# A change to a kernel

A Trainium2 kernel in raw Bass. Each change is traced through the code before it is run; then its result is given, and at the end why.

## The inputs

From the reference program:

~~~python
D_MODEL = 1024
BATCH = 1
SEQ = 512
DEPTH = 2
N_MIXERS = 2
PLE_DIM = 256
ATT_HEADS = 16
ATT_HEAD_DIM = 64
ATT_WIDTH = ATT_HEADS * ATT_HEAD_DIM
QUERY_BLOCK = 128
REC_HEADS = 8
REC_KEY_DIM = 128
REC_VAL_DIM = 128
REC_WIDTH = REC_HEADS * REC_KEY_DIM
REC_VWIDTH = REC_HEADS * REC_VAL_DIM
CHUNK = 64
N_ATT_LAYERS = (DEPTH + 1) // 2
N_REC_LAYERS = DEPTH // 2
EPS = 1e-6
DEPTH_2 = 1
HEAD_DIM = 64
N_HEADS_A = 8
N_HEADS_B = 8
WIDTH_A = N_HEADS_A * HEAD_DIM
WIDTH_B = N_HEADS_B * HEAD_DIM
ROPE_DIM = HEAD_DIM // 4
ROPE_THETA = 500000.0
IDX_HEADS = 8
IDX_DIM = 64
TOPK_MAX = 256
BLOCK_Q = 128
D_FF = 4 * D_MODEL
IN_SPLITS = (WIDTH_A, WIDTH_A, WIDTH_A,
             WIDTH_B, WIDTH_B, WIDTH_B,
             IDX_HEADS * IDX_DIM, IDX_DIM,
             IDX_HEADS,
             D_MODEL, D_MODEL)
IN_COLS = sum(IN_SPLITS)
_drawn_inputs = setup_inputs
def setup_inputs(seed=0):
    out = dict(first_inputs(seed))
    for name, value in second_inputs(seed + 1).items():
        if name != "x":
            out[name + "_2"] = value
    return out
def setup_inputs(seed=0):
    import zlib
    import numpy as np
    out = dict(_drawn_inputs(seed))
    spreads = {}
    factors = {'b_ada_2': 4.807, 'g_post_mix_2': 3.677, 'g_pre_ffn_2': 3.712, 'g_post_ffn_2': 3.82}
    for name, (base, spread) in spreads.items():
        noise = np.random.default_rng([zlib.crc32(name.encode()), seed]).standard_normal(out[name].shape)
        drawn = base * np.exp(spread * noise) if base else spread * noise
        out[name] = __import__('jax').numpy.asarray(drawn.astype(out[name].dtype))
    for name, factor in factors.items():
        out[name] = (out[name] * factor).astype(out[name].dtype)
    return out
~~~

## The kernel

This version passes the check below. Parts that the changes do not touch are left out, as marked.

~~~python
from contextlib import ExitStack
import numpy as np
import concourse.bass as bass
from concourse import mybir
P = 128
T = 512
TT = T // P
D = 1024
KT = D // P
G = 512
HD = 64
NEG = -3.0e38
# ... lines 13 to 40 left out
MID_T = (4, 6, 12, 14)
def out_stages(l, extra):
    return [(f"outa{l}", "DDDD", 2, 0, 0), (f"pt{l}", "DD", 0, 0, 0), *extra, (f"outb{l}", "DDDD", 2, 0, 0),
            (f"mid{l}", MID, 2, 0, 0), (f"pg{l}", "A" * 7, 4, 8, 0)]
STAGES = [
    ("tv0", "AAAA", 2, 0, 0), ("v0", "AAAA", 2, 0, 0), ("fl0", "A", 0, 0, 0), ("q0", "A" * 8, 4, 0, 0), ("ka0", "AAAA", 2, 0, 0),
    ("ada_r", "A", 0, 0, 0), ("kb0", "AAAA", 2, 0, 0), ("ada_c", "A", 0, 0, 0), ("g0", "", 4, 0, 0),
    *out_stages(0, []),
    ("tv1", TV, 2, 0, 0), ("v1", "AAAA", 2, 0, 0), ("fq1", "A" * 16, 8, 8, 0), ("ada_l", "D", 0, 0, 0), ("g1", "", 4, 0, 0),
# ... lines 50 to 57 stand in the diff
for _name, _who, *_use in STAGES:
    BASE[_name] = tuple(_at)
    WHO += _who
    _at = [a + b for a, b in zip(_at, [len(_who), *_use])]
CHUNKS = _at[1]
def turned_rows(t):
    return BASE["outb2"][0] + 3 if t == 0 else BASE["norm3"][0] + 2 * (t - 1)
# ... lines 65 to 70 stand in the diff
    return BASE[f"tv{l + 1}"][0] + TV_G if m == 7 else BASE[f"pg{l}"][0] + m
def rows_of_steps(t):
    return 8 * (t // 3) + ATT_COUNT[t % 3]
def tiles_behind(dense, t):
    return sum(dense[:t + 2]) // KT
class Chain:
    def __init__(self, eng, sem):
        self.eng, self.sem, self.n = eng, sem, 0
    def mark(self, ins):
        self.n += 1
        ins.then_inc(self.sem, 1)
    def wait(self):
        self.eng.wait_ge(self.sem, self.n)
    def after(self, ins):
        self.mark(ins)
        self.wait()
def build(nc, a):
    ctx = ExitStack()
    with ctx:
# ... lines 90 to 96 left out
        at = {x: slots_at + 4 * 4096 * j for j, x in enumerate("ABCD")}
        slot = {x: slots[:, 4096 * j:4096 * j + 4096] for j, x in enumerate("ABCD")}
        feat = {x: slot[x][:, :].rearrange("p (k t) -> p k t", k=KT) for x in "ABCD"}
        tok = {x: slot[x][:, :].rearrange("p (t d) -> p t d", t=TT) for x in "ABCD"}
        xh, xl = sb("xh", [P, KT, T], F32R), sb("xl", [P, KT, T], F32R)
        y_at = nc.sbuf_base
        yh = sb("yh", [P, KT, T], F32R)
        yl_at = nc.sbuf_base
        yl = sb("yl", [P, KT, T], F32R)
        wk = nc.alloc_sbuf_tensor_at("work_hi", [P, KT, T], F32, offset=y_at)
        wl = nc.alloc_sbuf_tensor_at("work_lo", [P, KT, T], F32, offset=yl_at)
        raw, wh, wlo = [], [], []
        for s in range(SLOTS):
            raw_at = nc.sbuf_base
            raw.append(sb(f"w_raw{s}", [P, 4, G]))
            wlo.append(nc.alloc_sbuf_tensor_at(f"w_lo{s}", [P, 4, G], F32R, offset=raw_at))
            wh.append(sb(f"w_hi{s}", [P, 4, G], F32R))
# ... lines 114 to 119 stand in the diff
        grow = sb("gain_row", [P, D])
        mask_at = nc.sbuf_base
        mask = sb("causal_mask", [P, T])
        ident = sb("ident", [P, P])
        small = sb("small_columns", [P, P + KT])
        gain0 = small[:, P:P + KT]
        modc, c_col = small[:, 0:48], small[:, 48:56]
        g_mix, g_post_mix, g_ffn, g_post_ffn = (small[:, 56 + 8 * j:64 + 8 * j] for j in range(4))
        lb_in = small[:, 88:104].rearrange("p (l k) -> p l k", l=2)
# ... lines 129 to 150 left out
        ada_acc = [wl[:, j, :] for j in range(4, 8)] + [ev[:, j, :] for j in range(4)] + [wl[:, j, :] for j in range(4, 8)]
        ada_rows = ada_acc[0]
        msum = stat2[:, 0:32]
        tok_p = slot["C"][:, 0:1024].rearrange("p (t d) -> p t d", t=TT)
        junk = [slot["C"][:, 2048 + D * j:3072 + D * j] for j in range(2)]
        mod_rows = slot["C"][0:48, 1024:1152]
        p_h = nc.alloc_sbuf_tensor_at("p_hi", [P, 2, T], F32R, offset=at["D"])
        p_l = nc.alloc_sbuf_tensor_at("p_lo", [P, 2, T], F32R, offset=at["D"] + 4096)
        g_row, s_row = slot["B"][:, 0:D], slot["B"][:, D:2 * D]
        g_row3, s_row3 = slot["A"][:, 0:D], slot["A"][:, D:2 * D]
        wfl = slot["B"][:, 3 * D:4 * D].rearrange("p (k n) -> p k n", k=KT)
# ... lines 162 to 167 stand in the diff
        def stk_rest(t):
            return stk_home[t % 2] if t else stk_turned
        isc = slot["A"][:, 2048:3328]
        level = ev[:, 0, 0:192].rearrange("p (l s) -> p l s", l=6).bitcast(I32)
        r_sc = [wk[:, 4 + e, :] for e in range(2)]
        def gate1(tile):
            return wk[:, 6 + tile, :] if tile < 2 else feat["A"][:, tile - 2, :]
        r_f2 = wk[:, 0:4, :].rearrange("p a (b c) -> p (a b) c", b=2)
        r_tree = wl[:, 0:4, :].rearrange("p a (b c) -> p (a b) c", b=2)
        r_kt = [wl[:, 4 + e, 0:384] for e in range(2)]
        r_st = [[wl[:, 4 + e, 384:512]] + [wl[:, 6, (2 * e + j) * P:(2 * e + j + 1) * P] for j in range(2)] for e in range(2)]
# ... lines 179 to 186 left out
        ps = ctx.enter_context(nc.psum_tensor("banks", [P, 8, 512], F32))
        w_landed = [sem(f"w_landed{s}") for s in range(SLOTS)]
        w_split, w_ready, w_free = sem("w_split"), sem("w_ready"), sem("w_free")
        bank_full, free = sem("bank_full"), {"A": sem("free_act"), "D": sem("free_dve")}
        ev_free, hi_done = sem("ev_free"), sem("hi_done")
        const_in, late_in = sem("const_in"), sem("late_in")
        dve_self, act_self = sem("dve_self"), sem("act_self")
        stored = sem("stored")
        S = {}
        def sg(name):
            if name not in S:
                S[name] = sem(name)
            return S[name]
        def emptied(n):
            return free[WHO[n]], WHO[:n + 1].count(WHO[n])
        def cols(w, c0, n=G, k0=0, kn=4):
            return w[k0 * P:(k0 + kn) * P, c0:c0 + n].rearrange("(k p) n -> p k n", p=P)
# ... lines 204 to 207 left out
        wff1, wff2 = a["w_ff1_2"][0], a["w_ff2_2"][0]
# ... lines 209 to 214 left out
        def by_bank(c, n):
            released[c] = (bank_full, n + 1)
# ... lines 217 to 254 left out
        for g in range(4):
            by_bank(BASE["merge2"][1] + g, BASE["merge2"][0] + 4 * g + 3)
        by_groups("outa2", 1)
        by_count(BASE["outb2"][1])
        by_bank(BASE["outb2"][1] + 1, out_bank(2, 3))
        by_count(BASE["norm3"][1])
        by_bank(BASE["norm3"][1] + 1, BASE["norm3"][0] + 9)
        n, c = BASE["ffn"][0], BASE["ffn"][1]
# ... lines 263 to 272 stand in the diff
        @block.sync
        def _(sp):
            count = [0]
            def slot_of():
                c = count[0]
                if c >= SLOTS:
                    sp.wait_ge(*released[c - SLOTS])
                count[0] += 1
                return c % SLOTS
            def load(src, kn=4):
                s = slot_of()
                sp.dma_start(raw[s][:, 0:kn, :], src).then_inc(w_landed[s], 16)
# ... lines 285 to 288 left out
            def load_beside(w, c0):
                for t in range(4):
                    s = slot_of()
                    sp.dma_start(beside_r[s], cols(w, c0 + t * 256, 256, kn=KT)).then_inc(w_landed[s], 16)
# ... lines 293 to 296 left out
            def load_ada(c):
                if c >= 3:
                    sp.wait_ge(sg("ada_used"), c - 2)
                sp.dma_start(ada_w[c % 3], cols(wada, c // 2 * G, k0=4 * (c % 2))).then_inc(sg(f"ada_landed{c % 3}"), 16)
            first = [2 * D, 2 * D + G, 0, G, D, D + G]
            for k in range(2):
                sp.dma_start(x_cols[:, k, :], a["c_x_cols"][k * P:k * P + P, :]).then_inc(sg(f"first_in{k}"), 16)
                s = slot_of() if k == 0 else 0
                sp.dma_start(raw[0][:, k, :], win0[k * P:k * P + P, first[0]:first[0] + G]).then_inc(sg(f"first_in{k}"), 16)
            for j in range(1, 4):
# ... lines 307 to 309 left out
                sp.dma_start(raw[s][:, 2 * (j % 2):2 * (j % 2) + 2, :], cols(win0, first[0], k0=2 * j, kn=2))\
                  .then_inc(w_landed[s] if j % 2 else sg(f"first_in{j + 1}"), 16)
            n_ada = 0
            for adas in (0, 0, 3, 0, 0, 2, 3, 3, 1, 3):
# ... lines 314 to 317 left out
                if count[0] == 3:
                    sp.dma_start(h[:, :, :], a["x"][0].rearrange("(t p) d -> p t d", p=P)).then_inc(sg("x_in"), 16)
# ... lines 320 to 324 left out
            sp.wait_ge(bank_full, BASE["outb0"][0] + 4)
# ... lines 326 to 341 left out
            for g in (2, 6, 5, 0, 1, 3, 4):
                load_groups(win2, 1, g * G)
            load_beside(win2, 3656)
            load_beside(win2, 4680)
            for n in range(2):
                load(cols(a["w_up_a_2"][0], n * G))
                load(cols(a["w_up_b_2"][0], n * G))
            load_groups(wout2, 2)
            for i in range(9):
# ... lines 351 to 357 stand in the diff
            for t in range(TT):
                sp.wait_ge(sg("final"), t + 1)
                sp.dma_start(a["out"][0][t * P:t * P + P, :], h[:, t, :]).then_inc(stored, 16)
# ... lines 361 to 367 stand in the diff
                        pool.wait_ge(sg("first_hi"), 2 * (4 * c + k) + 2)
                        pool.tensor_tensor(wlo[s][:, k, :], raw[s][:, k, :], wh[s][:, k, :].bitcast(F32), ALU.subtract).then_inc(sg("v_lo"), 1)
                    continue
                if c == BASE["norm3"][1] + 1:
                    for k in range(4):
                        pool.wait_ge(sg("n3_hi"), k + 1)
                        ins = pool.tensor_tensor(wlo[s][:, k, :], raw[s][:, k, :], wh[s][:, k, :].bitcast(F32), ALU.subtract)
                    ins.then_inc(w_ready, 1)
                    continue
                pool.wait_ge(w_split, c - 1)
                if 2 <= c - BASE["g1"][1] < 5:
                    pool.wait_ge(sg("kd_ready"), 2 * (c - BASE["g1"][1]))
# ... lines 380 to 385 stand in the diff
                if n >= 8:
                    pe.wait_ge(*emptied(n - 8))
            def bank(n):
                return ps[:, n % 8, :]
            def three(out, s, k, act_h, act_l, ak, m, feature_major, start, stop):
                cut = slice(m * P, m * P + P)
                if feature_major:
                    w_h, w_l, x_h, x_l = wh[s][:, k, cut], wlo[s][:, k, cut], act_h[:, ak, :], act_l[:, ak, :]
                    pe.matmul(out, w_h, x_h, start=start, stop=False)
                    pe.matmul(out, w_h, x_l, start=False, stop=False)
                    return pe.matmul(out, w_l, x_h, start=False, stop=stop)
                w_h, w_l, x_h, x_l = wh[s][:, k, :], wlo[s][:, k, :], act_h[:, ak, cut], act_l[:, ak, cut]
# ... lines 398 to 406 stand in the diff
                            if tile_ready:
                                pe.wait_ge(*tile_ready(m))
                        for k in range(kn):
                            if ready and m == 0:
                                pe.wait_ge(ready[0], ready[1] + 4 * ch + k + 1)
                            mm = three(bank(n + m), (c + ch) % SLOTS, k, act_h, act_l, a0 + 4 * ch + k, m,
                                       feature_major, ch == 0 and k == 0, ch == chunks - 1 and k == kn - 1)
                        if ch == chunks - 1:
                            mm.then_inc(bank_full, 1)
                        elif m == 3:
                            mm.then_inc(w_free, 1)
                        if between:
                            between(ch, m)
            def group_by_halves(n, c, act_h, act_l, tile_ready=None, last=None, ahead_of_last=None):
                for half in range(2):
                    for ch in range(2):
                        if half == 0:
                            pe.wait_ge(w_ready, c + (ch - 1))
                        for m in (2 * half, 2 * half + 1):
# ... lines 426 to 428 left out
                            if ch == 0:
                                wait_bank(at_bank)
                                if tile_ready:
                                    pe.wait_ge(*tile_ready(m))
# ... lines 433 to 435 left out
                            if ch == 1:
                                mm.then_inc(bank_full, 1)
# ... lines 438 to 443 left out
            def turn(n, t, src, ready):
                pe.wait_ge(*ready)
                for b in range(2):
# ... lines 447 to 450 left out
                    tr.then_inc(bank_full, 1)
# ... lines 452 to 454 left out
            def norm_and_values(name, ready):
                n0, c, _, _ = BASE[name]
# ... lines 457 to 462 left out
                for ch in range(2):
                    for m in range(2):
                        if m == 0:
                            pe.wait_ge(w_ready, c + (ch - 1))
                        if ch == 0:
                            pe.wait_ge(*emptied(n0 + TV_T[m] + 1))
                            wait_bank(n0 + TV_V[m])
                        if (ch, m) == (1, 1):
                            part(1, 1, 0, 1)
                            turn(n0 + TV_T[2], 2, tok["D"], (ready, 3))
                            part(1, 1, 1, 3).then_inc(bank_full, 1)
                        elif ch == 1:
                            part(m, ch).then_inc(bank_full, 1)
# ... lines 476 to 478 left out
                for m in range(2, 4):
                    pe.wait_ge(*emptied(n0 + TV_T[m] + 1))
# ... lines 481 to 484 left out
                    part(m, 1).then_inc(bank_full, 1)
            def beside(x, tile, k):
                c = BASE[x][1] + tile // 2
                cut = slice(tile % 2 * P, tile % 2 * P + P)
                if k == 0:
                    pe.wait_ge(sg(x + "_free"), tile + 1)
                    pe.wait_ge(w_ready, c - 1)
                w_h, w_l = beside_h[c % SLOTS][:, k, cut], beside_l[c % SLOTS][:, k, cut]
# ... lines 493 to 497 left out
            def all_banks_free(name):
                for n in range(BASE[name][0] - 8, BASE[name][0]):
                    pe.wait_ge(*emptied(n))
            def attention(x, pairs, bias, side, dense, probs, turned, q_of, k_of, v_of, ahead=None):
# ... lines 502 to 527 left out
                def sums(t):
# ... lines 529 to 617 left out
            def out_and_ple(l):
                groups(f"outa{l}", 1, False, act_h=yh, act_l=yl, ready=(sg("rec_split" if l else "fox_split"), 0),
                       tile_ready=None if l else lambda m: (sg("fox_out"), 8 if m == 3 else 7),
                       between=last_pair_turned if l else None)
# ... lines 622 to 636 left out
                n0, c0, _, _ = BASE[f"mid{l}"]
# ... lines 638 to 676 left out
            for i in range(4):
# ... lines 678 to 713 left out
                for e in range(2):
                    v0 = (2 * i + e) * P
                    pe.wait_ge(sg("kd_copied"), 2 * i + (e + 1))
                    for j in range(TT - 1):
                        cut = slice(j * P, j * P + P)
                        mm = pe.matmul(ps[:, 5 + e, cut], r_kt[e][:, cut], tok["D"][:, j, v0:v0 + P], start=True, stop=True)
                    mm.then_inc(sg("state_add"), 1)
                for e in range(2):
# ... lines 722 to 724 left out
                    for j in range(TT):
                        cut = slice(j * P, j * P + P)
# ... lines 727 to 735 left out
            def permuted(n, m, matrix, src):
                pe.wait_ge(*emptied(m))
                wait_bank(n)
                pe.matmul(bank(n), matrix, src, start=True, stop=True).then_inc(bank_full, 1)
            n, c, _, _ = BASE["qi2"]
# ... lines 741 to 747 left out
            mm.then_inc(bank_full, 1)
# ... lines 749 to 756 left out
            mm.then_inc(bank_full, 1)
            permuted(n + 10, n + 2, perm, ev[:, 2, :])
            permuted(n + 11, n + 3, perm, ev[:, 3, :])
            n, c, _, _ = BASE["vb2"]
            for m in range(TT):
                wait_bank(n)
                for ch in range(2):
                    if m == 0:
                        pe.wait_ge(w_ready, c + (ch - 1))
# ... lines 766 to 769 left out
                mm.then_inc(bank_full, 1)
                pe.wait_ge(sg("roped"), 1)
                pe.wait_ge(ev_free, BASE["qi2"][2] + 5 + m)
                for q in range(1, TT):
# ... lines 774 to 776 left out
                    for e in range(2):
                        hs = slice(HD * e, HD * e + HD)
                        pe.matmul(bank(n + 2 * q + e - 1)[:, 0:kw], feat["A"][hs, m, q * P:q * P + P], ki_raw[hs, 0:kw],
                                  start=True, stop=True).then_inc(bank_full, 1)
# ... lines 781 to 835 left out
            n0, c0, _, _ = BASE["merge2"]
# ... lines 837 to 841 left out
            groups("outa2", 1, False, ready=(sg("merged"), 0))
# ... lines 843 to 845 left out
            n0, c, _, _ = BASE["norm3"]
            turn_rows(1)
            def half_of(half, m, ch):
                cut, s, w = slice(2 * half * P, 2 * half * P + 2 * P), (c + ch) % SLOTS, slice(m * P, m * P + P)
# ... lines 850 to 855 left out
            pe.wait_ge(*emptied(turned_rows(1) + 1))
            for ch in range(2):
                pe.wait_ge(w_ready, c + (ch - 1))
# ... lines 859 to 861 left out
                        turn_rows(2 + m // 2)
            pe.wait_ge(*emptied(turned_rows(3) + 1))
            for ch in range(2):
                for m in range(4):
                    mm = half_of(1, m, ch)
                    if ch == 1:
                        mm.then_inc(bank_full, 1)
                    elif m == 3:
# ... lines 870 to 884 stand in the diff
            highs = [0]
            def high(c):
                assert c == highs[0], (c, highs[0])
                highs[0] += 1
                s = c % SLOTS
                act.wait_ge(w_landed[s], 16 * (c // SLOTS + 1))
                kn = rows_of_chunk(c)
                act.activation(wh[s][:, 0:kn, :], raw[s][:, 0:kn, :], ACT.Copy).then_inc(w_split, 1)
            def high_after(name, d=0):
                high(BASE[name][1] + d + 2)
            def empty(n, dst, func=ACT.Copy, **kw):
                act.wait_ge(bank_full, n + 1)
                act.activation(dst, ps[:, n % 8, :], func, **kw).then_inc(free["A"], 1)
            def empty_to_ev(n, u, func=ACT.Copy, **kw):
                act.wait_ge(ev_free, u + 1)
                empty(n, ev[:, u % 4, :], func, **kw)
            squares = []
            def square(name, src, total, to=None):
# ... lines 903 to 906 left out
                act.activation(to, src, ACT.Square, scale=1.0 / 32.0, accum_out=total).then_inc(sg(name + "_squared"), 1)
# ... lines 908 to 911 left out
            def root(name, dst, x, bias):
                act.wait_ge(*squares[-1])
                act.activation(dst, x, ACT.Sqrt, bias=bias).then_inc(sg(name + "_root"), 1)
            def square_of_bank(name, n, total):
                act.wait_ge(bank_full, n + 1)
                square(name, ps[:, n % 8, :], total)
            def turned(name, n, t):
                for b in range(2):
                    act.wait_ge(bank_full, n + b + 1)
                    act.activation(xh[:, 4 * b:4 * b + 4, t * P:t * P + P], ps[:, (n + b) % 8, :].rearrange("p (k c) -> p k c", k=4),
                                   ACT.Copy).then_inc(sg(name + "_hi"), 1)
# ... lines 923 to 943 left out
            def out_and_ple(l):
# ... lines 945 to 957 left out
                for k in range(2):
                    act.wait_ge(bank_full, n + k + 1)
                    act.activation(p_h[:, k, :], ps[:, (n + k) % 8, :], ACT.Copy).then_inc(sg(f"pt{l}_hi"), 1)
                if l == 1:
                    n = BASE["modt"][0]
                    act.wait_ge(bank_full, n + 1)
                    act.activation(mod_rows, ps[0:48, n % 8, 0:P], ACT.Copy).then_inc(free["A"], 1)
                    act.wait_ge(*emptied(n))
# ... lines 966 to 988 left out
                n0, _, u0, _ = BASE[f"pg{l}"]
# ... lines 990 to 1055 left out
                g, th = feat["A"][:, tile, :], feat["B"][:, tile, :]
# ... lines 1057 to 1116 left out
            n0, _, u0, _ = BASE["fq1"]
# ... lines 1118 to 1132 left out
            def far(i, e, s):
                w = 1 << s - 1
                act.wait_ge(sg("lev_used"), 16 * i + (2 * s + e + 1))
                for b in range(0, P, 2 * w):
                    ins = act.activation(chunked(r_sc[e], slice(b, b + w), b + w, w), chunked(ps[:, e, 0:TT * w], slice(b, b + w), 0, w), ACT.Copy)
                ins.then_inc(sg("far_kept"), 1)
            act.wait_ge(sg("r_cleared"), 1)
            for i in range(4):
                beside("g1", 2 * i, gate1(2 * i))
                for e in range(2):
                    act.wait_ge(sg("lev_kept"), 12 * i + (e + 11))
                    for b in range(0, P, 32):
                        ins = act.activation(chunked(r_sc[e], slice(b, b + 32), b, 32), chunked(r_near[e], slice(b, b + 32), 0, 32), ACT.Copy)
# ... lines 1146 to 1167 left out
                for e in range(2):
                    for j in range(TT):
                        ins = act.activation(tok["D"][:, j, (2 * i + e) * P:(2 * i + e + 1) * P], ps[:, 3 + e, j * P:j * P + P],
# ... lines 1171 to 1205 left out
            n, _, u, _ = BASE["qi2"]
# ... lines 1207 to 1214 left out
            for m in range(TT):
# ... lines 1216 to 1218 left out
                for j in range(6):
# ... lines 1220 to 1222 left out
                    act.wait_ge(bank_full, n + 7 * m + j + 2)
                    kw = (j // 2 + 2) * P
                    act.activation(idx_r[b % 4][:, 0:kw], ps[:, (n + 7 * m + j + 1) % 8, 0:kw], ACT.Relu).then_inc(free["A"], 1)
# ... lines 1226 to 1229 left out
            act.wait_ge(ev_free, BASE["qka2"][2] + 4)
# ... lines 1231 to 1248 left out
            act.sem_inc(sg("ga2_free"), 1)
            act.preload_act_table_set("natural_log_exp_and_others")
            def stick_sigmoid(t, of_z):
                w = STK_COLS[t % 3]
                dst = stk_att[t % 3] if of_z else stk_rest(t)
# ... lines 1254 to 1263 left out
            act.sem_inc(sg("gb2_free"), 1)
# ... lines 1265 to 1273 left out
            for t in range(STK_STEPS):
# ... lines 1275 to 1282 left out
                act.activation(stk_turned[:, :, 0:w], ps[:, 4:6, 0:w], ACT.Copy).then_inc(sg("stk_moved"), 1)
# ... lines 1284 to 1293 left out
            n0, _, u0, _ = BASE["merge2"]
# ... lines 1295 to 1315 left out
            add_eps("outa2", stat[:, 0:4])
# ... lines 1317 to 1321 left out
            def high_by_tiles(k0):
                c = BASE["norm3"][1] + 1
                s = c % SLOTS
                if k0 == 0:
                    act.wait_ge(w_landed[s], 16 * (c // SLOTS + 1))
                for k in (k0, k0 + 1):
                    act.activation(wh[s][:, k, :], raw[s][:, k, :], ACT.Copy).then_inc(sg("n3_hi"), 1)
# ... lines 1329 to 1341 left out
            act.sem_inc(w_split, 1)
            highs[0] += 1
            square_of_row(3)
            turned("norm3", turned_rows(2), 2)
            turned("norm3", turned_rows(3), 3)
            act.wait_ge(sg("post2"), TT)
            act.dma_start(grow[:, :], mods.ap()[5].partition_broadcast(P)).then_inc(sg("gain_row_in"), 16)
            n, c, u, _ = BASE["norm3"]
            high(c + 2)
            for m in range(4):
# ... lines 1352 to 1368 stand in the diff
                square("post3", tok["B"][:, t, half * G:half * G + G], stat[:, 4 * half + t:4 * half + t + 1])
                if m == 3:
                    add_eps("post3", stat[:, 0:4])
                if m == 4:
                    act.wait_ge(sg("post3_eps"), 1)
                if m >= 4:
                    root("post3", stat[:, 12 + t:13 + t], stat[:, 4 + t:5 + t], stat[:, t:t + 1])
        @block.vector
        def _(dve):
            V = Chain(dve, dve_self)
            dve.sem_inc(ev_free, 4)
            X = (xh, xl)
            Y = (yh, yl)
            def split_tile(src, s, dst, k):
                dve.tensor_copy(dst[0][:, k, :], src).then_inc(hi_done, 1)
                dve.wait_ge(hi_done, s + 1)
                return dve.tensor_tensor(dst[1][:, k, :], src, dst[0][:, k, :].bitcast(F32), ALU.subtract)
            def lows(name, n, t):
                for b in range(2):
                    x = [y[:, 4 * b:4 * b + 4, t * P:t * P + P] for y in X]
                    dve.wait_ge(sg(name + "_hi"), 2 * t + (b + 1))
                    dve.tensor_tensor(x[1], ps[:, (n + b) % 8, :].rearrange("p (k c) -> p k c", k=4), x[0].bitcast(F32), ALU.subtract)\
                       .then_inc(free["D"], 1)
# ... lines 1392 to 1398 left out
            def unit_rows(name, t, g, s=None):
# ... lines 1400 to 1404 left out
                dve.sem_inc(sg(name + "_xn"), 1)
            def gained(t, g, half):
                cut = slice(half * G, half * G + G)
                V.mark(dve.tensor_tensor(tok["D"][:, t, cut], h[:, t, cut], g[:, cut], ALU.mult))
            def whole_rows(name, t, g, s=None):
# ... lines 1410 to 1415 left out
                dve.sem_inc(sg(name + "_xn"), 1)
            def first_half(l):
                n = BASE[f"outa{l}"][0]
                dve.wait_ge(sg("gain_row_in"), 16 * (l + 1))
                for m in range(TT):
                    dve.wait_ge(sg(f"outa{l}_squared"), m + 1)
                    dve.tensor_tensor(tok["B"][:, m, 0:G], ps[:, (n + m) % 8, :], grow[:, 0:G], ALU.mult).then_inc(free["D"], 1)
            def gain_of_second_half(l, m):
                n = out_bank(l, m)
                dve.wait_ge(sg(f"outb{l}_squared"), m + 1)
                V.mark(dve.tensor_tensor(tok["B"][:, m, G:D], ps[:, n % 8, :], grow[:, G:D], ALU.mult))
                dve.wait_ge(sg(f"outb{l}_root"), m + 1)
                V.wait()
                dve.reciprocal(stat[:, 12 + m:13 + m], stat[:, 12 + m:13 + m]).then_inc(free["D"], 1)
            def new_rows(l, m):
                dve.wait_ge(*emptied(out_bank(l, m)))
                dve.scalar_tensor_tensor(out=h[:, m, :], in0=tok["B"][:, m, :], scalar=stat[:, 12 + m:13 + m], in1=h[:, m, :],
                                         op0=ALU.mult, op1=ALU.add).then_inc(sg(f"post{l}"), 1)
# ... lines 1434 to 1436 left out
            def out_and_ple(l):
                first_half(l)
                n = BASE[f"pt{l}"][0]
                for k in range(2):
                    dve.wait_ge(sg(f"pt{l}_hi"), k + 1)
                    dve.tensor_tensor(p_l[:, k, :], ps[:, (n + k) % 8, :], p_h[:, k, :].bitcast(F32), ALU.subtract).then_inc(free["D"], 1)
# ... lines 1443 to 1446 left out
                n0, _, u0, _ = BASE[f"pg{l}"]
                name = f"tv{l + 1}"
                g, s_ = g_row, s_row if l else None
                def add_gated(m):
                    half, t = divmod(m, 4)
                    dve.wait_ge(*emptied(gate_bank(l, m)))
                    e = ev[:, (u0 + m) % 4, :]
                    hh = h[:, t, half * G:half * G + G]
                    V.after(dve.tensor_tensor(e, e, tok["A"][:, t, half * G:half * G + G], ALU.mult))
                    V.after(dve.tensor_tensor(hh, hh, e, ALU.add))
                    dve.sem_inc(ev_free, 1)
                    dve.sem_inc(sg(f"pg{l}_h"), 1)
# ... lines 1459 to 1465 left out
                if l:
# ... lines 1467 to 1469 left out
                    dve.sem_inc(sg("ki_split"), 1)
# ... lines 1471 to 1618 left out
            for m in range(TT):
                x, x_h, x_l = (y[:, 4:8, m * P:m * P + P] for y in (x_cols, xh, xl))
# ... lines 1621 to 1645 left out
            n0, _, u0, _ = BASE["fq1"]
# ... lines 1647 to 1649 left out
                V.mark(dve.tensor_scalar(feat["B"][:, m, :], e, lbc[:, 0, m:m + 1], lbc[:, 1, m:m + 1], ALU.mult, ALU.add))
                V.after(dve.tensor_scalar(feat["C"][:, m, :], e, lbc[:, 5, m:m + 1], lbc[:, 0, m:m + 1], ALU.mult, ALU.add))
# ... lines 1652 to 1665 left out
            dve.sem_inc(free["D"], 1)
# ... lines 1667 to 1676 left out
                dve.scalar_tensor_tensor(out=feat["B"][:, k, :], in0=ps[:, b, :], scalar=ocol[:, 0:1], in1=gate1(k),
                                         op0=ALU.mult, op1=ALU.mult).then_inc(sg("o_gated"), 1)
            def split_output(k):
                dve.wait_ge(sg("o_gated"), k + 1)
                V.after(dve.tensor_copy(yh[:, k, :], feat["B"][:, k, :]))
                dve.tensor_tensor(yl[:, k, :], feat["B"][:, k, :], yh[:, k, :].bitcast(F32), ALU.subtract).then_inc(sg("rec_split"), 1)
# ... lines 1683 to 1687 left out
                        dve.tensor_tensor(q_[e], q_[e], feat["B"][:, 2 * i + e, :], ALU.mult).then_inc(sg("lev_qk"), 1)
# ... lines 1689 to 1745 left out
            n, _, u, _ = BASE["qi2"]
            ki_sin, turned = feat["A"][:, 4, :], ps[:, (n + 9) % 8, :].rearrange("p (t c) -> p t c", t=TT)
            dve.wait_ge(bank_full, n + 10)
# ... lines 1749 to 1751 left out
            dve.sem_inc(free["D"], 3)
            V.after(dve.tensor_tensor(ki_raw, ki_raw, ki_sin, ALU.add))
            dve.sem_inc(sg("roped"), 1)
            def index_sums(m):
                for j in range(6):
# ... lines 1757 to 1759 left out
                    dve.wait_ge(*emptied(BASE["vb2"][0] + 7 * m + j + 1))
# ... lines 1761 to 1764 left out
                    dve.sem_inc(sg("idx_acc"), 1)
            for m, b in enumerate((5, 6, 10, 11)):
                rope_tile(n + b, u + m, feat["A"][:, m, :])
# ... lines 1768 to 1791 left out
            def rope_of_group(g):
# ... lines 1793 to 1796 left out
                dve.tensor_tensor(r, r, w, ALU.add).then_inc(sg("roped"), 1)
# ... lines 1798 to 1803 left out
            dve.wait_ge(*emptied(BASE["merge2"][0] - 1))
# ... lines 1805 to 1817 left out
            def stick_products(t):
# ... lines 1819 to 1826 left out
                V.wait()
# ... lines 1828 to 1835 left out
            for t in range(STK_STEPS):
# ... lines 1837 to 1842 left out
                if t == STK_STEPS - 2:
                    dve.wait_ge(sg("gb2_free"), 3)
                    for j in range(2):
                        dve.tensor_copy(feat["D"][:, 3 + 4 * j, :], ev[:, j, :]).then_inc(sg("gb2_moved"), 1)
            stick_split(3)
            n0, _, u0, s0 = BASE["merge2"]
            for g in range(4):
                for m in range(4):
                    k = 4 * (g // 2) + m
                    dve.wait_ge(*emptied(n0 + 4 * g + m))
# ... lines 1853 to 1856 left out
                    else:
                        V.after(dve.tensor_tensor(e, e, feat["D"][:, GATE_B[k], :], ALU.mult))
                        V.after(dve.tensor_tensor(e, ya, e, ALU.add))
                        split_tile(e, s0 + k, X, k).then_inc(sg("merged"), 1)
                        dve.wait_ge(sg("merged"), k + 1)
                    dve.sem_inc(ev_free, 1)
# ... lines 1863 to 1866 left out
            whole_rows("norm3", 0, g_row3, s_row3)
            whole_rows("norm3", 1, g_row3, s_row3)
            second_half(2, 2)
            lows("norm3", turned_rows(0), 0)
            gain_of_second_half(2, 3)
            lows("norm3", turned_rows(1), 1)
            new_rows(2, 3)
            whole_rows("norm3", 2, g_row3, s_row3)
            whole_rows("norm3", 3, g_row3, s_row3)
# ... lines 1876 to 1904 stand in the diff
                V.after(dve.tensor_tensor(tok["D"][:, t, 0:G], tok["B"][:, t, 0:G], grow[:, 0:G], ALU.mult))
            for t in range(TT):
                m = 4 + t
                y = tok["B"][:, t, G:D]
                dve.wait_ge(bank_full, n + m + 1)
                dve.tensor_tensor(y, y, ps[:, (n + m) % 8, :], ALU.add).then_inc(free["D"], 1)
                dve.wait_ge(*emptied(n + m))
                V.mark(dve.tensor_tensor(tok["D"][:, t, G:D], y, grow[:, G:D], ALU.mult))
                dve.wait_ge(sg("post3_root"), t + 1)
                V.after(dve.reciprocal(stat[:, 12 + t:13 + t], stat[:, 12 + t:13 + t]))
                dve.scalar_tensor_tensor(out=h[:, t, :], in0=tok["D"][:, t, :], scalar=stat[:, 12 + t:13 + t], in1=h[:, t, :],
                                         op0=ALU.mult, op1=ALU.add).then_inc(sg("final"), 1)
# ... lines 1917 to 1977 left out
~~~

## The check

Each version is built for the chip and then run in the instruction-level simulator with its race detector on. The run must end, and the outputs must be finite and agree with the reference within bounds. A version can fail by a data race, a semaphore race, a deadlock, NaN or inf, wrong values, a read of memory that it has not written, or a refusal by the build. The simulator fills memory that was never written with NaN and refuses most reads of bytes that still belong to an earlier tile.

## Change 1, to the kernel above

~~~diff
--- before.py
+++ after.py
@@ -50,8 +50,8 @@
     *out_stages(1, [("modt", "A", 0, 0, 0)]),
     ("tv2", TV, 2, 0, 0), ("qi2", "AAAAAAADDDAA", 2, 4, 0), ("vb2", "AAAAAAA" * 4, 2, 0, 0), ("qka2", "A" * 8, 4, 0, 0),
     ("b2", "A" * 8, 4, 0, 0), ("ga2", "", 4, 0, 0), ("gb2", "", 4, 0, 0), ("merge2", "A" * 16, 4, 16, 8),
-    ("outa2", "DDDD", 2, 0, 0), ("outb2", "DDDDDD", 2, 0, 0), ("norm3", "DDDDDDAAAA", 2, 4, 4),
-    ("ffn", "AAAADDDDDDDD" * 7 + "D" * 8, 30, 28, 28),
+    ("outa2", "DDDD", 2, 0, 0), ("outb2", "DDDDDD", 2, 0, 0), ("norm3", "DDDDDDAAAA", 2, 4, 0),
+    ("ffn", ("AAAA" + "D" * 14) * 7 + "D" * 8, 30, 28, 4),
 ]
 OUT2 = (0, 1, 2, 5)
 BASE, WHO, _at = {}, "", [0, 0, 0, 0]
@@ -65,6 +65,8 @@
 def out_bank(l, m):
     return BASE[f"outb{l}"][0] + (OUT2[m] if l == 2 else m)
 SLOTS = 3
+PRODUCTS = [("B11", "A11", 1), ("T1", "S1", 5), ("B22", "S4", 3), ("T3", "S3", 7), ("B21", "A12", 2), ("T2", "S2", 6), ("T4", "A22", 4)]
+LAST_OF_K0, LAST_OF_K1 = 2 * 3 + 1, 2 * 4 + 1
 def tiles_done(step):
     return (STK_AHEAD + sum(a + b for a, b in STK_DENSE[:step + 1])) // KT
 def gate_bank(l, m):
@@ -114,6 +116,7 @@
         beside_h = [x[:, :, :].rearrange("p a (b c) -> p (a b) c", b=2) for x in wh]
         beside_l = [x[:, :, :].rearrange("p a (b c) -> p (a b) c", b=2) for x in wlo]
         beside_r = [x[:, :, :].rearrange("p a (b c) -> p (a b) c", b=2) for x in raw]
+        by_k_h, by_k_l, by_k_r = ([x[:, :, :].rearrange("p (k n) c -> p k n c", k=2) for x in w] for w in (wh, wlo, raw))
         ev_at = nc.sbuf_base
         ev = sb("ev", [P, 4, T])
         grow_at = nc.sbuf_base
@@ -162,6 +165,28 @@
         wfl_h = nc.alloc_sbuf_tensor_at("w_fl_hi", [P, KT, P], F32R, offset=at["B"] + 4096)
         wfl_l = nc.alloc_sbuf_tensor_at("w_fl_lo", [P, KT, P], F32R, offset=at["B"] + 8192)
         strict_neg = grow[:, 0:P]
+        t_at = {1: at["C"], 2: at["C"] + 8192, 3: at["D"], 4: at["D"] + 8192}
+        t_raw = {j: nc.alloc_sbuf_tensor_at(f"t_raw{j}", [P, 2, G], F32, offset=o) for j, o in t_at.items()}
+        t_low = {j: nc.alloc_sbuf_tensor_at(f"t_lo{j}", [P, 2, G], F32R, offset=o) for j, o in t_at.items()}
+        t_high = {j: nc.alloc_sbuf_tensor_at(f"t_hi{j}", [P, 2, G], F32R, offset=o + 4096) for j, o in t_at.items()}
+        y_op = [x[:, :, :].rearrange("p k t -> p (k t)") for x in (yh, yl, wl)]
+        def y_parts(x):
+            left, right, sums = y_op[x][:, 0:G], y_op[x][:, G:3 * G], y_op[x][:, 3 * G:7 * G]
+            return left.rearrange("p (k t) -> p k t", k=2), right.rearrange("p (k t) -> p k t", k=2), sums
+        def y_operand(x, name):
+            left, right, sums = y_parts(x)
+            if name == "A11":
+                return left
+            if name in ("A12", "A22"):
+                return right[:, :, 0:2 * P] if name == "A12" else right[:, :, 2 * P:T]
+            j = int(name[1]) - 1
+            return sums[:, j * G:j * G + G].rearrange("p (k t) -> p k t", k=2)
+        def product_sum(j, m):
+            if j in (2, 3):
+                return tok["B"][:, m, (j - 2) * G:(j - 1) * G]
+            if j in (4, 5):
+                return tok["B"][:, 2 + m, (j - 4) * G:(j - 3) * G]
+            return feat["A"][:, {1: 0, 6: 2, 7: 4}[j] + m, :]
         stk_att = [slot["A"][:, 1024 * (r + 1):1024 * (r + 2)].rearrange("p (e c) -> p e c", e=2) for r in range(3)]
         stk_home = [tok["C"][:, 2 * r:2 * r + 2, 0:G] for r in range(2)]
         stk_turned = ev[:, 2:4, :]
@@ -263,10 +288,12 @@
         for i in range(1, 9):
             if i < 8:
                 by_group(c, n)
-                n, c = n + 4, c + 2
-            for g in range(2):
-                by_bank(c + g, n + 4 * g + 3)
-            n, c = n + 8, c + 2
+                by_bank(c + 2, n + 4 + LAST_OF_K0)
+                by_bank(c + 3, n + 4 + LAST_OF_K1)
+                n, c = n + 18, c + 4
+            else:
+                for g in range(2):
+                    by_bank(c + g, n + 4 * g + 3)
         assert sorted(released) == list(range(CHUNKS)), CHUNKS
         ctx.enter_context(nc.allow_non_contiguous_dma(reason="small columns of gains"))
         block = ctx.enter_context(nc.Block())
@@ -351,7 +378,12 @@
                 if i < 8:
                     load(cols(wff1, i * G))
                     load(cols(wff1, i * G, k0=4))
-                if i > 0:
+                if 0 < i < 8:
+                    for k0 in (4 * i - 4, 4 * i - 2):
+                        s = slot_of()
+                        sp.dma_start(raw[s][:, :, :].rearrange("p (k n) c -> p k (n c)", k=2), cols(wff2, 0, D, k0=k0, kn=2))\
+                          .then_inc(w_landed[s], 16)
+                if i == 8:
                     load(cols(wff2, 0, k0=4 * (i - 1)))
                     load(cols(wff2, G, k0=4 * (i - 1)))
             assert count[0] == CHUNKS, (count[0], CHUNKS)
@@ -361,7 +393,7 @@
             sp.wait_ge(stored, 16 * TT)
         @block.gpsimd
         def _(pool):
-            for c in range(CHUNKS):
+            for c in range(BASE["ffn"][1]):
                 s, kn = c % SLOTS, rows_of_chunk(c)
                 if c < 2:
                     for k in range(4):
@@ -380,6 +412,42 @@
                 for k in range(kn):
                     ins = pool.tensor_tensor(wlo[s][:, k, :], raw[s][:, k, :], wh[s][:, k, :].bitcast(F32), ALU.subtract)
                 ins.then_inc(w_ready, 1)
+            rounded, c = [BASE["ffn"][1] - 2], BASE["ffn"][1]
+            def whole_chunk(c):
+                s = c % SLOTS
+                rounded[0] += 1
+                pool.wait_ge(w_split, rounded[0])
+                for k in range(4):
+                    ins = pool.tensor_tensor(wlo[s][:, k, :], raw[s][:, k, :], wh[s][:, k, :].bitcast(F32), ALU.subtract)
+                ins.then_inc(w_ready, 1)
+            def low_of_b(s, n, rounds, i, t_count):
+                pool.wait_ge(w_split, rounded[0] + rounds)
+                pool.wait_ge(sg("t_made"), 4 * i + t_count)
+                for k in range(2):
+                    ins = pool.tensor_tensor(by_k_l[s][:, k, n, :], by_k_r[s][:, k, n, :], by_k_h[s][:, k, n, :].bitcast(F32), ALU.subtract)
+                ins.then_inc(w_ready, 1)
+            def low_of_t(j, rounds):
+                pool.wait_ge(w_split, rounded[0] + rounds)
+                for k in range(2):
+                    ins = pool.tensor_tensor(t_low[j][:, k, :], t_raw[j][:, k, :], t_high[j][:, k, :].bitcast(F32), ALU.subtract)
+                ins.then_inc(w_ready, 1)
+            for i in range(1, 9):
+                if i < 8:
+                    whole_chunk(c)
+                    whole_chunk(c + 1)
+                    c += 2
+                    low_of_b(c % SLOTS, 0, 1, i - 1, 1)
+                    low_of_t(1, 2)
+                    low_of_b((c + 1) % SLOTS, 1, 3, i - 1, 3)
+                    low_of_t(3, 4)
+                    low_of_b((c + 1) % SLOTS, 0, 3, i - 1, 4)
+                    low_of_t(2, 5)
+                    low_of_t(4, 6)
+                    rounded[0] += 6
+                else:
+                    whole_chunk(c)
+                    whole_chunk(c + 1)
+                c += 2
         @block.tensor
         def _(pe):
             def wait_bank(n):
@@ -398,9 +466,9 @@
                 pe.matmul(out, x_h, w_h, start=start, stop=False)
                 pe.matmul(out, x_h, w_l, start=False, stop=False)
                 return pe.matmul(out, x_l, w_h, start=False, stop=stop)
-            def group(n, c, feature_major, act_h=xh, act_l=xl, a0=0, chunks=2, kn=4, ready=None, tile_ready=None, between=None):
+            def group(n, c, feature_major, act_h=xh, act_l=xl, a0=0, chunks=2, kn=4, ready=None, tile_ready=None, between=None, lows_done=None):
                 for ch in range(chunks):
-                    pe.wait_ge(w_ready, c + (ch - 1))
+                    pe.wait_ge(w_ready, (c - 2 if lows_done is None else lows_done) + ch + 1)
                     for m in range(4):
                         if ch == 0:
                             wait_bank(n + m)
@@ -870,15 +938,34 @@
                         mm.then_inc(w_free, 1)
             n, c, _, _ = BASE["ffn"]
             u0 = BASE["norm3"][2]
+            def weights(name, c):
+                j = int(name[1])
+                if name[0] == "T":
+                    return t_high[j][:, :, :], t_low[j][:, :, :]
+                s, col = (c + j - 1) % SLOTS, int(name[2]) - 1
+                return by_k_h[s][:, :, col, :], by_k_l[s][:, :, col, :]
+            ready = c - 2
             for i in range(1, 9):
                 if i < 8:
-                    group(n, c, True)
-                    n, c = n + 4, c + 2
-                if i > 0:
+                    group(n, c, True, lows_done=ready)
+                    n, c, ready = n + 4, c + 2, ready + 2
+                    pe.wait_ge(ev_free, u0 + 4 * i + 4)
+                    for j, (w_name, y_name, _) in enumerate(PRODUCTS):
+                        pe.wait_ge(w_ready, ready + j + 1)
+                        (w_h, w_l), (x_h, x_l) = weights(w_name, c), [y_operand(x, y_name) for x in range(2)]
+                        for m in range(2):
+                            wait_bank(n + 2 * j + m)
+                            out, cut = bank(n + 2 * j + m), slice(m * P, m * P + P)
+                            for k in range(2):
+                                pe.matmul(out, x_h[:, k, cut], w_h[:, k, :], start=k == 0, stop=False)
+                                pe.matmul(out, x_h[:, k, cut], w_l[:, k, :], start=False, stop=False)
+                                mm = pe.matmul(out, x_l[:, k, cut], w_h[:, k, :], start=False, stop=k == 1)
+                            mm.then_inc(bank_full, 1)
+                    n, c, ready = n + 14, c + 2, ready + 7
+                else:
                     pe.wait_ge(ev_free, u0 + 4 * i + 4)
                     for g in range(2):
-                        group(n + 4 * g, c + g, False, act_h=yh, act_l=yl, a0=4 * ((i - 1) % 2), chunks=1)
-                    n, c = n + 8, c + 2
+                        group(n + 4 * g, c + g, False, chunks=1, lows_done=ready + g)
         @block.scalar
         def _(act):
             A = Chain(act, act_self)
@@ -1352,17 +1439,36 @@
                 empty_to_ev(n + 6 + m, u + m, ACT.Relu)
             high(c + 3)
             n, c, u, _ = BASE["ffn"]
+            def high_of_t(j, made):
+                act.wait_ge(sg("t_made"), made)
+                act.activation(t_high[j][:, :, :], t_raw[j][:, :, :], ACT.Copy).then_inc(w_split, 1)
+            def high_of_first_columns(c):
+                assert c == highs[0], (c, highs[0])
+                highs[0] += 1
+                s = c % SLOTS
+                act.wait_ge(w_landed[s], 16 * (c // SLOTS + 1))
+                act.activation(by_k_h[s][:, :, 0, :], by_k_r[s][:, :, 0, :], ACT.Copy).then_inc(w_split, 1)
+            def high_of_y(i):
+                act.wait_ge(sg("sums_made"), i + 1)
+                left, right, sums = y_parts(0)
+                act.activation(sums, y_parts(2)[2], ACT.Copy).then_inc(sg("y_hi"), 1)
+                act.activation(right, ev[:, 2:4, :], ACT.Copy).then_inc(sg("y_hi"), 1)
+                act.activation(left, ev[:, 0:2, 0:2 * P], ACT.Copy).then_inc(sg("y_hi"), 1)
             for i in range(1, 9):
                 if i < 8:
-                    high(c + 2)
-                    for m in range(4):
+                    high_of_first_columns(c + 2)
+                    high_of_t(1, 4 * i - 3)
+                    high_of_y(i - 1)
+                    for m in range(2):
                         empty_to_ev(n + m, u + m, ACT.Relu)
                     high(c + 3)
-                    n, c, u = n + 4, c + 2, u + 4
-                if 0 < i < 8:
-                    high(c + 2)
-                    high(c + 3)
-                    n, c = n + 8, c + 2
+                    for j, made in ((3, 2), (2, 3), (4, 4)):
+                        high_of_t(j, 4 * i - 4 + made)
+                    for m in range(2, 4):
+                        empty_to_ev(n + m, u + m, ACT.Relu)
+                    n, c, u = n + 18, c + 4, u + 4
+                    high(c)
+                    high(c + 1)
             for m in range(8):
                 half, t = divmod(m, 4)
                 act.wait_ge(*emptied(n + m))
@@ -1876,29 +1982,79 @@
             lows("norm3", turned_rows(2), 2)
             lows("norm3", turned_rows(3), 3)
             n = BASE["norm3"][0]
-            def squared_relu(n, u, s, i):
+            def squared_relu(n, u):
                 for m in range(4):
                     dve.wait_ge(*emptied(n + m))
                     e = ev[:, (u + m) % 4, :]
-                    V.after(dve.tensor_tensor(e, e, e, ALU.mult))
-                    split_tile(e, s + m, Y, 4 * (i % 2) + m).then_inc(ev_free, 1)
-            squared_relu(n + 6, BASE["norm3"][2], BASE["norm3"][3], 0)
-            n, _, u, s = BASE["ffn"]
-            for i in range(1, 9):
-                if i < 8:
-                    squared_relu(n, u, s, i)
-                    n, u, s = n + 4, u + 4, s + 4
-                if i > 0:
-                    for m in range(8 if i < 8 else 4):
-                        y = tok["B"][:, m % 4, (m // 4) * G:(m // 4) * G + G]
-                        dve.wait_ge(bank_full, n + m + 1)
+                    V.mark(dve.tensor_tensor(e, e, e, ALU.mult))
+                V.wait()
+            def sums_of_y():
+                left, right = ev[:, 0:2, :], ev[:, 2:4, :]
+                s1, s2, s3, s4 = (y_operand(2, f"S{j}") for j in range(1, 5))
+                V.mark(dve.tensor_tensor(s1, left[:, :, 2 * P:T], right[:, :, 2 * P:T], ALU.add))
+                V.mark(dve.tensor_tensor(s3, left[:, :, 0:2 * P], left[:, :, 2 * P:T], ALU.subtract))
+                V.wait()
+                V.after(dve.tensor_tensor(s2, s1, left[:, :, 0:2 * P], ALU.subtract))
+                V.after(dve.tensor_tensor(s4, right[:, :, 0:2 * P], s2, ALU.subtract))
+                dve.sem_inc(sg("sums_made"), 1)
+            def lows_of_y(i):
+                for j, (src, hi, lo) in enumerate(zip((y_parts(2)[2], ev[:, 2:4, :], ev[:, 0:2, 0:2 * P]), y_parts(0)[::-1], y_parts(1)[::-1])):
+                    dve.wait_ge(sg("y_hi"), 3 * i + j + 1)
+                    V.mark(dve.tensor_tensor(lo, src, hi.bitcast(F32), ALU.subtract))
+                V.wait()
+                dve.sem_inc(ev_free, 4)
+            def landed(c):
+                dve.wait_ge(w_landed[c % SLOTS], 16 * (c // SLOTS + 1))
+            def t_made(ins):
+                V.after(ins)
+                dve.sem_inc(sg("t_made"), 1)
+            squared_relu(n + 6, BASE["norm3"][2])
+            n, c, u, s = BASE["ffn"]
+            for i in range(1, 8):
+                c += 2
+                b0, b1 = by_k_r[c % SLOTS], by_k_r[(c + 1) % SLOTS]
+                t1, t2, t3, t4 = (t_raw[j][:, :, :] for j in range(1, 5))
+                landed(c)
+                t_made(dve.tensor_tensor(t1, b0[:, :, 1, :], b0[:, :, 0, :], ALU.subtract))
+                sums_of_y()
+                lows_of_y(i - 1)
+                landed(c + 1)
+                t_made(dve.tensor_tensor(t3, b1[:, :, 1, :], b0[:, :, 1, :], ALU.subtract))
+                t_made(dve.tensor_tensor(t2, b1[:, :, 1, :], t1, ALU.subtract))
+                t_made(dve.tensor_tensor(t4, t2, b1[:, :, 0, :], ALU.subtract))
+                squared_relu(n, u)
+                n, c, u = n + 4, c + 2, u + 4
+                for j, (_, _, p) in enumerate(PRODUCTS):
+                    for m in range(2):
+                        b, x = n + 2 * j + m, product_sum(p, m)
+                        dve.wait_ge(bank_full, b + 1)
                         if i == 1:
-                            dve.tensor_copy(y, ps[:, (n + m) % 8, :]).then_inc(free["D"], 1)
+                            ins = dve.tensor_copy(x, ps[:, b % 8, :])
                         else:
-                            dve.wait_ge(*emptied(n + m - (12 if i < 8 else 8)))
-                            dve.tensor_tensor(y, y, ps[:, (n + m) % 8, :], ALU.add).then_inc(free["D"], 1)
-                    n += 8
-            n -= 8
+                            ins = dve.tensor_tensor(x, x, ps[:, b % 8, :], ALU.add)
+                        V.mark(ins)
+                        dve.wait_ge(dve_self, V.n)
+                        dve.sem_inc(free["D"], 1)
+                n += 14
+                if i == 7:
+                    for m in range(4):
+                        split_tile(ev[:, m, :], s + m, X, m).then_inc(ev_free, 1)
+            for m in range(2):
+                p = {j: product_sum(j, m) for j in range(1, 8)}
+                V.mark(dve.tensor_tensor(p[2], p[1], p[2], ALU.add))
+                V.mark(dve.tensor_tensor(p[6], p[1], p[6], ALU.add))
+                V.mark(dve.tensor_tensor(p[3], p[3], p[5], ALU.add))
+                V.wait()
+                V.mark(dve.tensor_tensor(p[7], p[6], p[7], ALU.add))
+                V.mark(dve.tensor_tensor(p[3], p[3], p[6], ALU.add))
+                V.wait()
+                V.mark(dve.tensor_tensor(p[4], p[7], p[4], ALU.subtract))
+                V.mark(dve.tensor_tensor(p[5], p[7], p[5], ALU.add))
+                V.wait()
+            for m in range(4):
+                y = tok["B"][:, m, 0:G]
+                dve.wait_ge(bank_full, n + m + 1)
+                dve.tensor_tensor(y, y, ps[:, (n + m) % 8, :], ALU.add).then_inc(free["D"], 1)
             dve.wait_ge(sg("gain_row_in"), 64)
             for t in range(TT):
                 dve.wait_ge(*emptied(n + t))
~~~

### Trace

1. Hunks in order.
- STAGES: norm3 splits go 4→0. ffn banks become 7×(4 A + 14 D) + 8 D, chunks stay 30, ev 28, splits 4.
- PRODUCTS, LAST_OF_K0=7 and LAST_OF_K1=9 are new.
- by_k_* are views of wh, wlo and raw.
- t_raw, t_low and t_high lie in slots C and D. y_op covers yh, yl and wl. product_sum lies in slots A and B.
- The release table and the sync loads of w_ff2 change, now two k rows by 1024 columns.
- Pool: separate ffn loop. PE: seven products per group. ACT: T highs and y highs. DVE: T's, sums, accumulation, final combination.

2. Is the algebra right? With A the transposed y, left = k tiles 0,1 and right = 2,3: s1=A21+A22, s3=A11-A21, s2=s1-A11, s4=A12-s2. T1=B12-B11, T3=B22-B12, T2=B22-T1, T4=T2-B21. The end gives p2=P1+P2 (C11), p3=P3+P5+P1+P6 (C12), p4=P1+P6+P7-P4 (C21), p5=P1+P6+P7+P5 (C22). product_sum places 2,3 in token rows m and 4,5 in rows 2+m, which are those quadrants. The algebra holds, provided every T is read as the full value.

3. Do the bank counts match? Each trip i<8 uses n..n+3 (A) and n+4..n+17 (D), and `n, c = n + 18, c + 4` agrees in the release table and ACT; PE and DVE add 4+14. DVE increments free["D"] 14 times per trip. Chunks: 7·4+2=30. Last trip: DVE's n is at the first of 8 D banks, so `bank_full, n + m + 1` is aligned.

4. Do w_split and w_ready match? On ACT one trip gives: first columns 1, T1 2, high(c+3) 3, T3 4, T2 5, T4 6. Pool's rounds are 1,2,3,4,3,5,6, then `rounded[0] += 6`. Start: rounded = ffn chunk − 2, first wait is c−1, as in the old loop. Pool's w_ready order is B11,T1,B22,T3,B21,T2,T4, exactly PRODUCTS. PE's ready moves by 2+7. Counts agree.

5. Can a slot be released early? b0 (chunk c+2) is freed at product 3 (T3, bank n+11). B11 is product 0, and T3's low follows ACT's high, which follows t_made 2, so DVE's reads of b0 are over. b1 is freed at product 4 (B21), whose low waits for t_made 4. Both are safe.

6. Is there a cycle? Trip 1: PE products 2 and 3 need banks n..n+3 emptied. ACT empties 0,1 after high_of_y, and 2,3 after the T highs, which need only DVE's T's. DVE forms T3, T2 and T4 after y_hi, which ACT raises after sums_made. Chunk c+3 needs w_free from the group's first half, which waits on no product. Product 4 needs n+4 emptied, which DVE does after squared_relu. No cycle shows. The trip after that repeats this, and i=7 ends in high(c), high(c+1) for the last two chunks.

7. ev and y: u0 is a multiple of 4 as far as the stages printed show. ev_free reaches u0+8 after lows_of_y(0), equal to PE's i=1 wait and above ACT's u0+5. After seven trips it is u0+32, plus four split_tile increments = u0+36, the i=8 wait. yl aliases wl: the sums are lowered in place after y_hi. The next overwrite follows DVE's wait on all 14 products. X is rewritten at i=7 only after those bank_full waits, when the groups reading xh are done.

8. In-place lows of raw chunks. Pool's low_of_b overwrites raw columns DVE also reads. B11: read by T1, wait t_made 1. B22: read by T3 and T2, wait 3. B21: read by T4, wait 4. All three guarded.

9. In-place lows of the T's: `t_raw` and `t_low` both use `offset=o`, so the same bytes. Who reads a raw T besides ACT and Pool? DVE: `t_made(dve.tensor_tensor(t2, b1[:, :, 1, :], t1, ALU.subtract))` reads t_raw[1], and T4 reads t_raw[2]. For T2, Pool's `low_of_t(2, 5)` comes after `low_of_b((c + 1) % SLOTS, 0, 3, i - 1, 4)`, which waited for t_made 4, so T4 has read it.

10. For T1, Pool runs `low_of_b(c % SLOTS, 0, 1, i - 1, 1)` (t_made ≥ 1 in trip 1), then `low_of_t(1, 2)`, whose only wait is `w_split, rounded[0] + rounds`. That is satisfied by ACT's high_of_t(1, 1), itself waiting t_made 1. Pool then writes t_low[1] over t_raw[1]. The wait for t_made 3 stands only in the following low_of_b, after that write.

11. Could DVE's read be ordered by another path? After T1 DVE runs sums_of_y, lows_of_y (waits y_hi from ACT), landed(c+1) and T3, then T2. ACT raises y_hi without waiting on Pool. landed(c+1) follows w_free of the group, which depends on ff1 lows and not on T1's low. So neither Pool's write after DVE's read, nor the reverse, is enforced. The engines are independent processors joined only by semaphores, as the Trainium skill's architecture overview states. Had Pool's write come first, T2 would be B22 minus the rounding residue of T1, spoiling T2 and T4.

12. Remaining places. Slots C and D before trip 1: DVE has already waited on the row turns, and norm3's transposes of tok D ended before lows. Slot A's gain rows are consumed by DVE itself. Sums p1, p6, p7 take feat A tiles 0–5, initialised by tensor_copy at i=1. Final tok D writes follow all product waits. Operands are SBUF or one PSUM input on DVE; Pool touches SBUF only.

13. Weighing: counts, banks, releases and algebra close. The certain fault is the unordered Pool write of t_low[1] against DVE's read of t_raw[1] for T2, in every trip from i=1. The race exists on every schedule. Wrong values would follow if Pool ran first, yet the detector should meet the conflict before the output comparison. Forecast: a data race in the first ffn trip.

Verdict before the run: it fails with a data race (chance of passing: 4 in 100).

### Result

The version failed with a data race.

~~~text
RaceCondition: Single-core race (core 0)
READ(t_raw1_60) without proper synchronization with prior op WRITE(t_lo1_64) which is Pool instruction #344, but this READ is only synchronized with Pool instructions through #337.
Prior Instruction I-806 :  PL TensorTensor wait:S[w_split]>=86 out=[dt.float32r@t_lo1_64_set:[[1024, 128], [1, 512]]] in=[dt.float32@t_raw1_60_set:[[1024, 128], [1, 512]], dt.float32@t_hi1_68_set:[[1024, 128], [1, 512]]] op=AluOpType.subtract 
Current Instruction I-14020 : DVE TensorTensor out=[dt.float32@t_raw2_61_set:[[1024, 128], [1, 1024]]] in=[dt.float32@w_raw0_set+512:[[2048, 128], [1024, 2], [1, 512]], dt.float32@t_raw1_60_set:[[1024, 128], [1, 1024]]] op=AluOpType.subtract  update:S[dve_self]++1
~~~

## Trying a fix

Step 10 found it: Pool #344 (I-806, write of t_lo1, waiting only `w_split` 86) is `low_of_t(1, 2)`; DVE's I-14020 is T2 reading t_raw1, synchronized only through #337. Pool must wait for T2, the trip's third `t_made`; other in-place lows already wait.

~~~diff
--- before.py
+++ after.py
@@ -438,4 +438,5 @@
                     c += 2
                     low_of_b(c % SLOTS, 0, 1, i - 1, 1)
+                    pool.wait_ge(sg("t_made"), 4 * (i - 1) + 3)
                     low_of_t(1, 2)
                     low_of_b((c + 1) % SLOTS, 1, 3, i - 1, 3)
~~~

The third `t_made` of the trip follows T2's completion, so Pool's write comes after the last raw read of T1. The new risk is a cycle: T2 needs `y_hi` and chunk c+1 landed, which rest on ACT and the first half of PE's group, neither waiting for T1's low. Counts of `w_ready` stay. A second fault hidden behind this race, or the numerical bounds, is the remaining risk. Chance of passing: 84 in 100.

The patched version passed the check.

The pass bears out that Pool's write of T1's low part lacked order behind T2's read; the patched version was not run on a chip. It is a cure: with `t_raw[1]` and `t_low[1]` on the same bytes, this order is needed. Moving `low_of_t(1, 2)` behind the B22 call, with `PRODUCTS` reordered to match, is another place, untried.

## Why change 1 failed

A low part written in place over its raw operand has to come after every engine's last read of the raw value, as engines run in parallel and synchronise only through semaphores, by the architecture page of the Trainium skill. Before the change, in the printed ffn code, only ACT and Pool read a raw chunk, so the `w_split` wait was enough; DVE's differences of weights brought a third reader, of the raw chunks and of the raw T1 and T2. A chip would be exposed: a late DVE read gets the residue, spoiling T2 and T4 (not run).

The trace in hindsight. The forecast was right. Steps 9 to 11 decided it, and the message confirms that exact pair.

Recounted: seven products of two banks, Pool rounds 1,2,3,4,3,5,6, and `ev_free` at u0+8, u0+32 and u0+36 all hold. The message fits trip 1: `w_split` 86 then puts the ffn base at chunk 84, and chunk 87 lands in `w_raw0`, as printed.

Step 11's `w_free` link and step 12's earlier uses of slots C and D rested partly on left-out lines. The try's argument against a cycle uses the same `w_free` link; the patched run ended, which settles that for the simulator. The patched version keeps the algebra, counts and releases of steps 2 to 8, and its pass settles the doubt about slots C and D for the simulator only.

To carry over. When a low part is written in place over its raw operand, list every reader of the raw bytes on other engines, and check that the write is ordered, directly or through other waits, after the last raw read on each of them, not just after the rounding that came first.
